# A change to a kernel

A Trainium2 kernel in Tile for eight cores. Each change is traced through the code before it is run; then its result is given, and at the end why.

## The inputs

From the reference program:

~~~python
D_MODEL = 2048
BATCH = 1
SEQ = 512
DEPTH = 1
N_MIXERS = 3
PLE_DIM = 256
D_FF = 4 * D_MODEL
CHUNK = 64
EPS = 1e-6
GLA_HEADS = 4
GLA_DK = D_MODEL // 2 // GLA_HEADS
GLA_DV = D_MODEL // GLA_HEADS
GLA_GATE_RANK = 16
GLA_GATE_NORM = 16.0
HGRN_EXPAND = 128
HGRN_HEADS = D_MODEL // HGRN_EXPAND
HGRN_DK = HGRN_EXPAND
HGRN_DV = D_MODEL // HGRN_HEADS
SSM_EXPAND = 2
SSM_DINNER = SSM_EXPAND * D_MODEL
SSM_HEADDIM = 64
SSM_HEADS = SSM_DINNER // SSM_HEADDIM
SSM_GROUPS = 8
SSM_STATE = 128
SSM_CONV = 4
SSM_CONV_DIM = SSM_DINNER + 2 * SSM_GROUPS * SSM_STATE
N_GLA = len(range(0, DEPTH, N_MIXERS))
N_HGRN = len(range(1, DEPTH, N_MIXERS))
N_SSM = len(range(2, DEPTH, N_MIXERS))
kernel_name = 'hybrid_gla_hgrn2_mamba2_trunk'
~~~

The reference program's inputs, by name, type and shape, before any split over the cores:

~~~text
x: bfloat16 [1, 512, 2048]
p: bfloat16 [1, 1, 512, 256]
norm_mix: bfloat16 [1, 2048]
norm_mlp: bfloat16 [1, 2048]
norm_ple: bfloat16 [1, 2048]
norm_final: bfloat16 [2048]
w_up: bfloat16 [1, 2048, 8192]
w_down: bfloat16 [1, 8192, 2048]
w_ple_proj: bfloat16 [1, 256, 2048]
w_ple_gate: bfloat16 [1, 2048, 2048]
gla_w_in: bfloat16 [1, 2048, 6160]
gla_w_gk2: bfloat16 [1, 16, 1024]
gla_b_gk: bfloat16 [1, 1024]
gla_gn: bfloat16 [1, 512]
gla_w_out: bfloat16 [1, 2048, 2048]
hgrn_lb_logits: bfloat16 [1, 2048]
hgrn_w_in: bfloat16 [0, 2048, 8192]
hgrn_gn: bfloat16 [0, 128]
hgrn_w_out: bfloat16 [0, 2048, 2048]
ssm_w_in: bfloat16 [0, 2048, 10304]
ssm_conv_w: bfloat16 [0, 4, 6144]
ssm_conv_b: bfloat16 [0, 6144]
ssm_dt_bias: bfloat16 [0, 64]
ssm_a_log: bfloat16 [0, 64]
ssm_d: bfloat16 [0, 64]
ssm_norm: bfloat16 [0, 4096]
ssm_w_out: bfloat16 [0, 4096, 2048]
~~~

## The kernel

This version passes the check below.

~~~python
import ml_dtypes
import numpy as np
from concourse import bass, mybir
from concourse.replica_groups import get_cc_xor_peer_info
BF = mybir.dt.bfloat16
F32 = mybir.dt.float32
I32 = mybir.dt.int32
U16 = mybir.dt.uint16
AF = mybir.ActivationFunctionType
OP = mybir.AluOpType
AX = mybir.AxisListType
G = [list(range(8))]
EPS = 1e-6
D = 2048
RC = (2.1893295583298267, -2.1917119826271994, 1.3154334852142027, -0.3130518062062385)
def input_shard_spec():
    c8 = ("core_a", "core_b", "hbm")
    return {
        "norm_mlp": (None, c8),
        "norm_ple": (None, c8),
        "norm_final": (c8,),
        "w_up": (None, None, c8),
        "w_down": (None, c8, None),
        "w_ple_proj": (None, None, c8),
        "w_ple_gate": (None, None, c8),
        "gla_w_gk2": (None, None, c8),
        "gla_b_gk": (None, c8),
        "gla_gn": (None, "hbm"),
        "gla_w_out": (None, None, c8),
    }
def _masks():
    s = np.arange(128)[:, None]
    t = np.arange(128)[None, :]
    out = np.zeros((128, 7, 128), np.float32)
    out[:, 0] = s == t
    for l in range(1, 8):
        same = (s >> l) == (t >> l)
        out[:, min(l, 5)] += same & (((s >> (l - 1)) & 1) == 0) & (((t >> (l - 1)) & 1) == 1)
    return out.reshape(128, 896).astype(ml_dtypes.bfloat16)
def _run(g):
    for _ in g:
        pass
def _mix(a, b, na, nb):
    da = db = False
    while not (da and db):
        for _ in range(na):
            if not da:
                da = next(a, StopIteration) is StopIteration
        for _ in range(nb):
            if not db:
                db = next(b, StopIteration) is StopIteration
def _take(g, n):
    for _ in range(n):
        next(g, None)
def kernel(tc, ins, outs):
    nc = tc.nc
    V, S, PE, PL, SY = nc.vector, nc.scalar, nc.tensor, nc.gpsimd, nc.sync
    out = outs[0]
    pid = SY.partition_id()
    x_in = ins["x"][0]
    w_in = ins["gla_w_in"][0].rearrange("(k p) n -> p k n", p=128)
    def kview(ap):
        return ap.rearrange("(k p) n -> p k n", p=128)
    identf_d = nc.inline_tensor(np.eye(128, dtype=np.float32), name="c_identf")
    ident_d = nc.inline_tensor(np.eye(128).astype(ml_dtypes.bfloat16), name="c_ident")
    masks_d = nc.inline_tensor(_masks(), name="c_masks")
    order = tc.manual_schedule()
    order.__enter__()
    with tc.sbuf_pool(name="per", bufs=1) as per, tc.psum_pool(name="ps", bufs=1) as psp:
        def psb():
            return psp.tile([128, 512], F32, name="big", tag="big", bufs=4)
        def pst(dt=BF):
            return psp.tile([128, 1024 if dt == BF else 512], dt, name="tr", tag="tr", bufs=2)
        def pss():
            return psp.tile([128, 512], F32, name="sm", tag="sm", bufs=2)
        def rsqrt_g(pool, ss, n, scale, nm, res, eps=EPS, parts=None):
            x = pool.tile([128, n], F32, name="nwx_" + nm, bufs=2)
            y = pool.tile([128, n], F32, name="nwy_" + nm, bufs=2)
            h = pool.tile([128, n], F32, name="nwh_" + nm, bufs=2)
            t = pool.tile([128, n], F32, name="nwt_" + nm, bufs=2)
            res.append(y)
            if parts is None:
                V.tensor_scalar(x[:], ss, scale, eps, OP.mult, OP.add)
            else:
                t8 = pool.tile([128, 8], F32, name="nw8_" + nm, bufs=2)
                V.scalar_tensor_tensor(t8[:], ss, scale, parts, OP.mult, OP.add, accum_out=x[:])
            yield
            V.tensor_scalar(y[:].bitcast(I32), x[:].bitcast(I32), -0.5, float(0x5F3759DF), OP.mult, OP.add)
            yield
            if n == 1:
                V.scalar_tensor_tensor(h[:], y[:], x[:], y[:], OP.mult, OP.mult)
            else:
                V.tensor_tensor(h[:], y[:], y[:], OP.mult)
                yield
                V.tensor_tensor(h[:], h[:], x[:], OP.mult)
            yield
            V.tensor_scalar(t[:], h[:], RC[3], RC[2], OP.mult, OP.add)
            yield
            V.tensor_tensor(t[:], t[:], h[:], OP.mult)
            yield
            V.scalar_tensor_tensor(t[:], t[:], RC[1], h[:], OP.add, OP.mult)
            yield
            V.scalar_tensor_tensor(y[:], t[:], RC[0], y[:], OP.add, OP.mult)
            yield
        def wait_for(late, early):
            tc.add_manual_dep(late.ins, early.ins.name, mybir.DependencyInfo(mybir.DependencyClass.Sync, mybir.DependencyReason.DATA),
                              reason="load order")
        wout = per.tile([128, 16, 256], BF, name="wout")
        wup = per.tile([128, 16, 1024], BF, name="wup")
        wple = per.tile([128, 2, 256], BF, name="wple")
        wdnA = per.tile([128, 4, 2048], BF, name="wdnA")
        og_r = per.tile([128, 16, 512], BF, name="og_r")
        hm_r = per.tile([128, 16, 512], BF, name="hm_r")
        at_r = per.tile([128, 1280], BF, name="at_r")
        ss1_r = per.tile([128, 2, 8, 2], F32, name="ss1_r")
        ss2_r = per.tile([128, 2, 8, 2], F32, name="ss2_r")
        ident = per.tile([128, 128], BF, name="ident")
        identf = per.tile([128, 128], F32, name="identf")
        eps8 = per.tile([128, 2, 8], F32, name="eps8")
        one_c = per.tile([128, 1], BF, name="one_c")
        nplc = per.tile([128, 2], F32, name="nplc")
        nv = per.tile([128, 16], F32, name="nv")
        gnh = per.tile([128, 2], F32, name="gnh")
        h1 = per.tile([128, 4, 256], F32, name="h1")
        xo = per.tile([128, 4, 256], BF, name="xo")
        r2 = per.tile([128, 2, 2], F32, name="r2")
        pleh = per.tile([128, 4, 256], F32, name="pleh")
        nfin = per.tile([128, 256], BF, name="nfin")
        nmlp = per.tile([128, 256], BF, name="nmlp")
        nple = per.tile([128, 256], BF, name="nple")
        p1_cm = tc.sbuf_pool(name="p1", bufs=1)
        p1 = p1_cm.__enter__()
        xT = p1.tile([128, 16, 512], BF, name="xT")
        wv = p1.tile([128, 16, 256], BF, name="wv")
        wlr = p1.tile([128, 16, 16], BF, name="wlr")
        wq = p1.tile([128, 16, 128], BF, name="wq")
        wk = p1.tile([128, 16, 128], BF, name="wk")
        wog = p1.tile([128, 16, 256], BF, name="wog")
        pin = p1.tile([128, 4, 256], BF, name="pin")
        wgk = p1.tile([16, 128], BF, name="wgk")
        masks = p1.tile([128, 7, 128], BF, name="masks")
        nrows = p1.tile([16, 128], BF, name="nrows")
        nrow2 = p1.tile([5, 128], BF, name="nrow2")
        ones_f = p1.tile([128, 256], F32, name="ones_f")
        nbgk = p1.tile([128, 1], F32, name="nbgk")
        ssx = p1.tile([128, 4], F32, name="ssx")
        v = p1.tile([128, 4, 256], BF, name="v")
        Rb = p1.tile([128, 512], F32, name="Rb")
        Bc = p1.tile([128, 512], F32, name="Bc")
        kT = p1.tile([128, 512], BF, name="kT")
        qT = p1.tile([128, 512], BF, name="qT")
        og = p1.tile([128, 2, 512], BF, name="og")
        atp = p1.tile([128, 1280], BF, name="atp")
        att = p1.tile([128, 1280], BF, name="att")
        p1a_cm = tc.sbuf_pool(name="p1a", bufs=1)
        p1a = p1a_cm.__enter__()
        xs = [p1a.tile([128, 2048], BF, name=f"xs{t}") if t < 2 else p1.tile([128, 2048], BF, name=f"xs{t}") for t in range(4)]
        pT = xs[2][:, 0:1024].rearrange("p (c t) -> p c t", c=2)
        wu = kview(ins["w_up"][0])
        wd = kview(ins["w_down"][0])
        wg = kview(ins["w_ple_gate"][0])
        S.dma_start(out=nrows[:], in_=ins["norm_mix"][0].rearrange("(k p) -> k p", p=128))
        SY.dma_start(out=ident[:], in_=ident_d[:])
        for tb in range(2):
            SY.dma_start(out=xs[tb][:], in_=x_in[tb * 128:(tb + 1) * 128, :])
        SY.dma_start(out=wlr[:], in_=w_in[:, :, 6144:6160])
        SY.dma_start(out=nrow2[0:2, :], in_=ins["gla_gn"][0].rearrange("(k p) -> k p", p=128))
        SY.dma_start(out=nrow2[2:3, :], in_=ins["gla_b_gk"][:, :])
        SY.dma_start(out=nrow2[3:5, :], in_=ins["norm_ple"][0].rearrange("(k p) -> k p", p=128))
        SY.dma_start(out=identf[:], in_=identf_d[:])
        SY.dma_start(out=wgk[:], in_=ins["gla_w_gk2"][0])
        SY.dma_start(out=wk[:], in_=w_in[:, :, bass.ds(pid * 128 + 1024, 128)])
        SY.dma_start(out=wq[:], in_=w_in[:, :, bass.ds(pid * 128, 128)])
        SY.dma_start(out=wog[:], in_=w_in[:, :, bass.ds(pid * 256 + 4096, 256)])
        SY.dma_start(out=masks[:].rearrange("p l t -> p (l t)"), in_=masks_d[:])
        SY.dma_start(out=wv[:], in_=w_in[:, :, bass.ds(pid * 256 + 2048, 256)])
        big = [SY.dma_start(out=xs[tb][:], in_=x_in[tb * 128:(tb + 1) * 128, :]) for tb in range(2, 4)]
        def load(dst, src, depth=2):
            d = SY.dma_start(out=dst, in_=src)
            if len(big) >= depth:
                wait_for(d, big[-depth])
            big.append(d)
        for j in range(4):
            load(wout[:, 4 * j:4 * j + 4, :], kview(ins["gla_w_out"][0])[:, 4 * j:4 * j + 4, :], 3)
            if j == 1:
                load(xo[:], x_in.rearrange("(b p) d -> p b d", p=128)[:, :, bass.ds(pid * 256, 256)], 3)
        load(nmlp[:], ins["norm_mlp"][0].unsqueeze(0).to_broadcast([128, 256]), 3)
        def load_up(mp):
            for j in range(4):
                load(wup[:, 4 * j:4 * j + 4, mp * 256:(mp + 1) * 256], wu[:, 4 * j:4 * j + 4, mp * 256:(mp + 1) * 256], 3)
        load_up(0)
        load(pin[:], ins["p"][0, 0].rearrange("(b p) d -> p b d", p=128), 3)
        load(wple[:], kview(ins["w_ple_proj"][0]), 3)
        def late_loads(mark):
            first = len(big)
            for mp in range(1, 4):
                load_up(mp)
            for i in range(first, first + 3):
                wait_for(big[i], mark)
            load(nple[:], ins["norm_ple"][0].unsqueeze(0).to_broadcast([128, 256]))
            load(nfin[:], ins["norm_final"][:].unsqueeze(0).to_broadcast([128, 256]))
        wz = p1a.tile([128, 512], BF, name="wz")
        wz2 = p1a.tile([128, 8], BF, name="wz2")
        V.memset(wz[:], 0.0)
        V.memset(one_c[:], 1.0)
        V.memset(eps8[:, 0, :], EPS / 8)
        V.memset(eps8[:, 1, :], EPS / 2)
        V.memset(ones_f[:], 1.0)
        S.activation(wz2[:], wz[:, 0:8], AF.Square)
        dum = per.tile([128, 1], F32, name="dum")
        def table(f):
            S.activation(dum[:], eps8[:, 0, 0:1], f)
        wps = psb()
        for i in range(8):
            PE.matmul(wps[:], wz[:, 0:128], wz[:], start=True, stop=True)
        tp0 = pst()
        PE.transpose(tp0[:, 0:16], nrows[:], ident[0:16, 0:16])
        V.tensor_copy(nv[:], tp0[:, 0:16])
        def vectors2():
            tp = pst()
            PE.transpose(tp[:, 0:5], nrow2[:], ident[0:5, 0:5])
            V.tensor_scalar(nbgk[:], tp[:, 2:3], -1.0, None, OP.mult)
            V.tensor_scalar(gnh[:], tp[:, 0:2], 0.5, None, OP.mult)
            V.tensor_copy(nplc[:], tp[:, 3:5])
        rx = []
        rps_ = {}
        def hsl(h):
            return slice(256 * h, 256 * h + 256)
        def xt_group(tb, k0, n, tp, on_act=False, fill=None):
            ts = slice(tb * 128, (tb + 1) * 128)
            for kk in range(n):
                PE.transpose(tp[:, kk * 128:(kk + 1) * 128], xs[tb][:, (k0 + kk) * 128:(k0 + kk + 1) * 128], ident[:])
            if on_act:
                for kk in range(n):
                    S.activation(xT[:, k0 + kk, ts], tp[:, kk * 128:kk * 128 + 128], AF.Copy, scale=nv[:, k0 + kk:k0 + kk + 1])
            elif fill is None:
                V.tensor_tensor(xT[:, k0:k0 + n, ts], tp[:, 0:n * 128].rearrange("p (k t) -> p k t", t=128),
                                nv[:, k0:k0 + n].unsqueeze(2).to_broadcast([128, n, 128]), OP.mult)
            else:
                for kk in range(n):
                    V.tensor_scalar(xT[:, k0 + kk, ts], tp[:, kk * 128:kk * 128 + 128], nv[:, k0 + kk:k0 + kk + 1], None, OP.mult)
                    next(fill, None)
                _run(fill)
        def psbt():
            return psb()[:].bitcast(BF)
        def xsq(tb):
            S.activation(wdnA[:, 0, :], xs[tb][:], AF.Square, accum_out=ssx[:, tb:tb + 1])
        def rx_g(h):
            return rsqrt_g(p1, ssx[:, 2 * h:2 * h + 2], 2, 1.0 / D, "x", rx)
        vps = {}
        def lr_mm(h):
            lp = pss()
            for u in range(2):
                for k in range(16):
                    PE.matmul(lp[:, u * 16:(u + 1) * 16], xT[:, k, hsl(h)][:, u * 128:u * 128 + 128], wlr[:, k, :], start=(k == 0), stop=(k == 15))
            return lp
        def v_mm(h):
            vps[h] = psb()
            for u in range(2):
                for k in range(16):
                    PE.matmul(vps[h][:, u * 256:(u + 1) * 256], xT[:, k, hsl(h)][:, u * 128:u * 128 + 128], wv[:, k, :], start=(k == 0), stop=(k == 15))
                    if k % 2:
                        yield
        def rb(h):
            rps = pss()
            for u in range(2):
                dg = p1.tile([128, 128], F32, name="dg", bufs=2)
                V.tensor_scalar(dg[:], identf[:], rx[h][:, u:u + 1], None, OP.mult)
                PE.matmul(rps[:, u * 128:(u + 1) * 128], ones_f[:, 0:128], dg[:], start=True, stop=True)
            S.copy(Rb[:, hsl(h)], rps[:, 0:256])
        def v_evac(h, u, on_act):
            if on_act:
                S.activation(v[:, 2 * h + u, :], vps[h][:, u * 256:(u + 1) * 256], AF.Copy, scale=rx[h][:, u:u + 1])
            else:
                V.tensor_scalar(v[:, 2 * h + u, :], vps[h][:, u * 256:(u + 1) * 256], rx[h][:, u:u + 1], None, OP.mult)
        def gk1(h, lp):
            lr = p1.tile([128, 2, 16], BF, name="lr", bufs=2)
            for u in range(2):
                S.activation(lr[:, u, :], lp[:, u * 16:(u + 1) * 16], AF.Copy, scale=rx[h][:, u:u + 1])
            tp = pss()
            tv = tp[:].bitcast(BF)
            for u in range(2):
                PE.transpose(tv[0:16, u * 128:(u + 1) * 128], lr[:, u, :], ident[:])
            lrT = p1.tile([16, 256], BF, name="lrT", bufs=1)
            S.copy(lrT[:], tv[0:16, 0:256])
            return lrT
        def decay_subs0(h):
            hs = hsl(h)
            dt_ = p1b.tile([128, 4, 256], F32, name="dt_", bufs=1)
            e = p1b.tile([128, 4, 256], BF, name="e", bufs=4)
            for i in range(4):
                L = 2 << i
                H = L // 2
                n = 256 // L
                Bv = Bc[:, hs].rearrange("p (n l) -> p n l", l=L)
                dv = dt_[:, i, :].rearrange("p (n l) -> p n l", l=L)
                mid = Bv[:, :, H - 1:H].to_broadcast([128, n, H])
                V.tensor_tensor(dv[:, :, 0:H], Bv[:, :, 0:H], mid, OP.subtract)
                yield
                V.tensor_tensor(dv[:, :, H:L], mid, Bv[:, :, H:L], OP.subtract)
                yield
                E_[h, i + 1] = e[:, i, :]
                if i % 2:
                    S.activation(e[:, i - 1:i + 1, :], dt_[:, i - 1:i + 1, :], AF.Exp, scale=1.0 / 16.0)
        def gk2(h, lrT):
            zp = pss()
            PE.matmul(zp[:, 0:256], wgk[:], lrT[:], start=True, stop=True)
            sp = p1.tile([128, 256], F32, name="sp", bufs=1)
            S.activation(sp[:], zp[:, 0:256], AF.Softplus, bias=nbgk[:], scale=-1.0)
            return sp
        def gk3(h, sp):
            V.tensor_tensor_scan(Bc[:, hsl(h)], ones_f[:], sp[:], 0.0, OP.mult, OP.add)
            nb = p1b.tile([128, 3], F32, name="nb", bufs=2)
            V.tensor_scalar(nb[:, 0:2], Bc[:, 256 * h + 127:256 * h + 256:128], -1.0 / 16.0, None, OP.mult)
            V.tensor_scalar(nb[:, 2:3], Bc[:, 256 * h + 127:256 * h + 128], 1.0 / 16.0, None, OP.mult)
            nb_[h] = nb
        def mm_fm(h, w, j, ps, c):
            for k in range(16):
                PE.matmul(ps[:, c:c + 256], w[:, k, j * 128:(j + 1) * 128], xT[:, k, hsl(h)], start=(k == 0), stop=(k == 15))
                yield
        def og_mm(h, gp):
            for j in range(2):
                yield from mm_fm(h, wog, j, gp, j * 256)
        def kq_evac(h, ps, dst, sc):
            V.scalar_tensor_tensor(dst[:, hsl(h)], ps[:, 0:256], sc, Rb[:, hsl(h)], OP.mult, OP.mult)
        og_ = {}
        def og_gt(h, gp):
            gt = p1b.tile([128, 2, 256], F32, name="gt", bufs=1)
            og_[h] = gt
            V.tensor_tensor(gt[:], gp[:].rearrange("p (j t) -> p j t", j=2), Rb[:, hsl(h)].unsqueeze(1).to_broadcast([128, 2, 256]), OP.mult)
        def og_fin(h):
            gt = og_[h]
            th = p1b.tile([128, 2, 256], F32, name="th", bufs=1)
            S.activation(th[:], gt[:], AF.Tanh, scale=0.5)
            V.scalar_tensor_tensor(og[:, :, hsl(h)], th[:], 1.0, gt[:], OP.add, OP.mult)
        E_ = {}
        nb_ = {}
        def decay1(h):
            hs = hsl(h)
            dt_ = p1b.tile([128, 3, 256], F32, name="dtp", bufs=1)
            e = p1b.tile([128, 4, 256], BF, name="e", bufs=4)
            for i in range(3):
                L = 32 << i
                H = L // 2
                n = 256 // L
                Bv = Bc[:, hs].rearrange("p (n l) -> p n l", l=L)
                dv = dt_[:, i, :].rearrange("p (n l) -> p n l", l=L)
                mid = Bv[:, :, H - 1:H].to_broadcast([128, n, H])
                PL.tensor_tensor(dv[:, :, 0:H], Bv[:, :, 0:H], mid, OP.subtract)
                PL.tensor_tensor(dv[:, :, H:L], mid, Bv[:, :, H:L], OP.subtract)
            for i in range(4):
                E_[h, 5 + i] = e[:, i, :]
            nb = nb_[h]
            B = Bc[:, hs]
            S.activation(e[:, 0:3, :], dt_[:, 0:3, :], AF.Exp, scale=1.0 / 16.0)
            S.activation(e[:, 3, 0:128], B[:, 0:128], AF.Exp, scale=1.0 / 16.0, bias=nb[:, 0:1])
            S.activation(e[:, 3, 128:256], B[:, 128:256], AF.Exp, scale=-1.0 / 16.0, bias=nb[:, 2:3])
            e9 = p1b.tile([128, 256], BF, name=f"e9{h}")
            if h == 0:
                S.activation(e9[:], B, AF.Exp, scale=1.0 / 16.0, bias=nb[:, 1:2])
            else:
                S.activation(e9[:], B, AF.Exp, scale=-1.0 / 16.0)
            E_[h, 9] = e9
        X_ = {}
        def halves(h, l, src, side):
            L = 1 << l
            H = L // 2
            vw = [a.rearrange("p (n l) -> p n l", l=L)[:, :, side * H:(side + 1) * H] for a in (X_[h, l][:], E_[h, l], src[:, hsl(h)])]
            return vw
        def att_k(h):
            for l in range(1, 9):
                X_[h, l] = p1b.tile([128, 256], BF, name="xl", bufs=8)
                a, b, c = halves(h, l, kT, 0)
                PL.tensor_tensor(a, b, c, OP.mult)
            if h == 1:
                X_[9, 0] = p1b.tile([128, 256], BF, name="x9k")
                PL.tensor_tensor(X_[9, 0][:], E_[0, 9][:], kT[:, 0:256], OP.mult)
        def att_g(h):
            hs = hsl(h)
            c0 = 384 * h
            ablk = atp[:, c0:c0 + 256].rearrange("p (b t) -> p b t", b=2)
            def qs(l):
                a, b, c = halves(h, l, qT, 1)
                V.tensor_tensor(a, b, c, OP.mult)
            def keep(pp, m):
                pv = pp[:, 0:256].rearrange("p (b t) -> p b t", b=2)
                mb = masks[:, m:m + 1, :].to_broadcast([128, 2, 128])
                if m == 0:
                    V.tensor_tensor(ablk, pv, mb, OP.mult)
                else:
                    V.copy_predicated(ablk, mb.bitcast(U16), pv)
            pend = None
            for l in range(0, 6):
                lt, rt, off = (kT, qT, 256 * h) if l == 0 else (X_[h, l], X_[h, l], 0)
                pp = pst(F32)
                for b in range(2):
                    o_ = off + b * 128
                    PE.matmul(pp[:, b * 128:(b + 1) * 128], lt[:, o_:o_ + 128], rt[:, o_:o_ + 128], start=True, stop=True)
                if l == 0:
                    qs(1)
                qs(l + 2)
                if pend:
                    keep(*pend)
                pend = (pp, l)
                yield
            x6, x7, x8 = (X_[h, l] for l in (6, 7, 8))
            for b in range(2):
                for q in range(2):
                    o_ = b * 128 + q * 64
                    PE.matmul(pp[64 * q:64 * q + 32, o_ + 32:o_ + 64], x6[:, o_:o_ + 32], x6[:, o_ + 32:o_ + 64], start=True, stop=True)
            qs(8)
            yield
            for b in range(2):
                o_ = b * 128
                PE.matmul(pp[0:64, o_ + 64:o_ + 128], x7[:, o_:o_ + 64], x7[:, o_ + 64:o_ + 128], start=True, stop=True)
            pp8 = pst(F32)
            PE.matmul(pp8[:, 0:128], x8[:, 0:128], x8[:, 128:256], start=True, stop=True)
            S.copy(atp[:, c0 + 256:c0 + 384], pp8[:, 0:128])
            keep(pp, 5)
            yield
            if h == 1:
                x9k = X_[9, 0]
                x9q = p1b.tile([128, 256], BF, name="x9q")
                V.tensor_tensor(x9q[:], E_[1, 9][:], qT[:, 256:512], OP.mult)
                pp = pst(F32)
                for s in range(2):
                    PE.matmul(pp[:, s * 256:(s + 1) * 256], x9k[:, s * 128:(s + 1) * 128], x9q[:], start=True, stop=True)
                S.copy(atp[:, 768:1280], pp[:])
                yield
        def acs(h):
            return slice(0, 384) if h == 0 else slice(384, 1280)
        def send_att(h):
            cs = acs(h)
            for arm in tc.SwitchCoreId([mybir.EngineType.Pool], n=128):
                p = get_cc_xor_peer_info(int(arm.logical), 1)
                cc.remote_dma(at_r[:, cs], atp[:, cs], remote_sem=cc.sems[h], pid=p.peer_pid,
                              routing_id=p.peer_routing_id, dma_engine_mask=p.peer_dma_mask)
                cc.wait_inc(cc.sems[h], bin(p.peer_dma_mask).count("1"), acquire=[at_r[:, cs]])
        def att_sum(h):
            cs = acs(h)
            V.tensor_tensor(att[:, cs], atp[:, cs], at_r[:, cs], OP.add)
        sq_ = {}
        def o_mm(h):
            hs = hsl(h)
            c0 = 384 * h
            ob = p1b.tile([128, 2, 256], BF, name="ob", bufs=1)
            sq = p1b.tile([128, 2, 256], BF, name="sq", bufs=1)
            op = psb()
            sq_[h] = sq, op
            for j in range(2):
                js = slice(j * 128, (j + 1) * 128)
                for u in range(2):
                    tt = 2 * h + u
                    mm = [(v[:, tt, js], att[:, c0 + u * 128:c0 + u * 128 + 128])]
                    if u == 1:
                        mm.append((v[:, tt - 1, js], att[:, c0 + 256:c0 + 384]))
                    if h == 1:
                        for s in range(2):
                            mm.append((v[:, s, js], att[:, 768 + s * 256 + u * 128:768 + s * 256 + u * 128 + 128]))
                    for i, (a, b_) in enumerate(mm):
                        PE.matmul(op[:, j * 256 + u * 128:j * 256 + (u + 1) * 128], a, b_, start=(i == 0), stop=(i == len(mm) - 1))
            for j in range(2):
                V.scalar_tensor_tensor(ob[:, j, :], op[:, j * 256:(j + 1) * 256], gnh[:, j:j + 1], og[:, j, hs], OP.mult, OP.mult)
            inc = cc.remote_dma_broadcast_einops(
                og_r[:].rearrange("p (r c) t -> p r c t", r=8)[:, :, :, hs], ob[:], remote_sem=cc.sems[2 + h], repeat="R p c t -> S p R c t")
            cc.wait_inc(cc.sems[2 + h], inc, acquire=[og_r[:, :, hs]])
        def o_ss(h):
            sq, op = sq_[h]
            S.activation(sq[:].rearrange("p j t -> p (j t)"), op[:], AF.Square)
            yield
            sp_ = pss()
            for u in range(2):
                for j in range(2):
                    PE.matmul(sp_[:, u:u + 1], sq[:, j, u * 128:(u + 1) * 128], one_c[:], start=(j == 0), stop=(j == 1))
            ssb = p1b.tile([128, 2], F32, name="ssb", bufs=2)
            V.tensor_copy(ssb[:], sp_[:, 0:2])
            inc = cc.remote_dma_broadcast_einops(ss1_r[:, h], ssb[:], remote_sem=cc.sems[4 + h], repeat="R p c -> S p R c")
            cc.wait_inc(cc.sems[4 + h], inc, acquire=[ss1_r[:, h]])
        rh = {}
        def rh_g(h):
            sr = per.tile([128, 4, 2], F32, name="sr", bufs=2)
            sv = ss1_r[:, h].rearrange("p (a b) c -> p a b c", b=2)
            V.tensor_tensor(sr[:], sv[:, :, 0, :], sv[:, :, 1, :], OP.add)
            rh[h] = []
            yield from rsqrt_g(per, sr[:].rearrange("p a c -> p (a c)"), 8, 1.0 / 512.0, "h", rh[h])
        hT_ = {}
        def wout_g(h):
            hT = per.tile([128, 2, 256], BF, name="hT", bufs=2)
            ssc = per.tile([128, 2], F32, name="ssc", bufs=2)
            hT_[h] = (hT, ssc)
            tp = pss()
            tpv = tp[:].bitcast(BF)
            def scaled(u, tb):
                hb = per.tile([128, 256], BF, name="hb", bufs=2)
                V.tensor_tensor(hb[:], h1[:, tb, :], nmlp[:], OP.mult)
                jk = per.tile([128, 256], BF, name="jk", bufs=1)
                S.activation(jk[:], h1[:, tb, :], AF.Square, accum_out=ssc[:, u:u + 1])
                return hb
            def turned(u, hb):
                for c in range(2):
                    PE.transpose(tpv[:, c * 256 + u * 128:c * 256 + u * 128 + 128], hb[:, c * 128:(c + 1) * 128], ident[:])
            for u in range(2):
                tb = 2 * h + u
                for hp in range(2):
                    ps = psb()
                    for w in range(2):
                        hd = 2 * hp + w
                        for k in range(4):
                            PE.matmul(ps[:, w * 256:(w + 1) * 256], og_r[:, 4 * hd + k, tb * 128:(tb + 1) * 128], wout[:, 4 * hd + k, :], start=(k == 0), stop=(k == 3))
                            yield
                    if u == 1 and hp == 1:
                        turned(0, hb)
                    for w in range(2):
                        hd = 2 * hp + w
                        V.scalar_tensor_tensor(h1[:, tb, :], ps[:, w * 256:(w + 1) * 256], rh[h][0][:, 2 * hd + u:2 * hd + u + 1],
                                               xo[:, tb, :] if hd == 0 else h1[:, tb, :], OP.mult, OP.add)
                hb = scaled(u, tb)
            yield
            turned(1, hb)
            V.tensor_copy(hT[:].rearrange("p c t -> p (c t)"), tpv[:, 0:512])
        def send_h1(h):
            hT, ssc = hT_[h]
            hs = hsl(h)
            inc = cc.remote_dma_broadcast_einops(
                hm_r[:].rearrange("p (r c) t -> p r c t", r=8)[:, :, :, hs], hT[:], remote_sem=cc.sems[6 + h], repeat="R p c t -> S p R c t")
            cc.wait_inc(cc.sems[6 + h], inc, acquire=[hm_r[:, :, hs]])
            inc = cc.remote_dma_broadcast_einops(ss2_r[:, h], ssc[:], remote_sem=cc.sems[8 + h], repeat="R p c -> S p R c")
            cc.wait_inc(cc.sems[8 + h], inc, acquire=[ss2_r[:, h]])
        def ple_all():
            for c in range(2):
                tp = psbt()
                for tb in range(4):
                    PE.transpose(tp[:, tb * 128:(tb + 1) * 128], pin[:, tb, c * 128:(c + 1) * 128], ident[:])
                S.copy(pT[:, c, :], tp[:, 0:512])
                yield
        def ple_mm():
            for tb in range(4):
                pp = pss()
                for c in range(2):
                    PE.matmul(pp[:, 0:256], pT[:, c, tb * 128:(tb + 1) * 128], wple[:, c, :], start=(c == 0), stop=(c == 1))
                S.activation(pleh[:, tb, :], pp[:, 0:256], AF.Copy, scale=0.5)
                yield
        def up_g(h, mps):
            hs = hsl(h)
            for mp in mps:
                up = psb()
                for u in range(2):
                    m = 2 * mp + u
                    for k in range(16):
                        PE.matmul(up[:, u * 256:(u + 1) * 256], wup[:, k, m * 128:(m + 1) * 128], hm_r[:, k, hs], start=(k == 0), stop=(k == 15))
                        yield
                p2, aT = late
                rl = p2.tile([128, 512], F32, name="rl", bufs=2)
                S.activation(rl[:], up[:], AF.Relu)
                V.tensor_tensor(aT[:, 2 * mp:2 * mp + 2, hs], rl[:].rearrange("p (u t) -> p u t", u=2), up[:].rearrange("p (u t) -> p u t", u=2), OP.mult)
        late = []
        cc_cm = tc.collective(replica_groups=G, shared_outs=[og_r[:], hm_r[:], ss1_r[:], ss2_r[:], at_r[:]], sems=10)
        cc = cc_cm.__enter__()
        xsq(0)
        xsq(1)
        xt_group(0, 0, 8, pst())
        xt_group(0, 8, 8, pst())
        xt_group(1, 0, 8, psbt())
        xt_group(1, 8, 4, psbt(), on_act=True)
        xt_group(1, 12, 4, psbt(), fill=rx_g(0))
        table(AF.Softplus)
        vectors2()
        p1a_cm.__exit__(None, None, None)
        p1b_cm = tc.sbuf_pool(name="p1b", bufs=1, reuse_waits="tile")
        p1b = p1b_cm.__enter__()
        def gates(h, k, between=None):
            lp = lr_mm(h)
            _take(k, 5)
            lrT = gk1(h, lp)
            _take(k, 2)
            sp = gk2(h, lrT)
            if between:
                next(between)
            rb(h)
            table(AF.Exp)
            gk3(h, sp)
            _take(k, 3)
            if between:
                _run(between)
            _run(k)
        def kq_rest(h, kp, r):
            qp = psb()
            _run(mm_fm(h, wq, 0, qp, 0))
            d = decay_subs0(h)
            _take(d, 4)
            kq_evac(h, kp, kT, 1.0)
            if h == 1:
                late_loads(S.copy(dum[:], nb_[1][:, 0:1]))
            _mix(d, r, 1, 1)
            decay1(h)
            att_k(h)
            kq_evac(h, qp, qT, 1.0 / 16.0)
        kp = psb()
        gates(0, mm_fm(0, wk, 0, kp, 0))
        kq_rest(0, kp, iter(()))
        gp = psb()
        go = og_mm(0, gp)
        at = att_g(0)
        _take(go, 3)
        for n in (4, 3, 3, 3, 3, 3, 2, 2):
            _take(at, 1)
            _take(go, n)
        _run(at)
        send_att(0)
        xsq(2)
        _run(go)
        og_gt(0, gp)
        xt_group(2, 0, 8, pst())
        xt_group(2, 8, 8, psbt())
        og_fin(0)
        vm = v_mm(0)
        _take(vm, 8)
        xsq(3)
        v_evac(0, 0, True)
        att_sum(0)
        xt_group(3, 8, 8, pst(), on_act=True)
        xt_group(3, 0, 8, psbt(), fill=rx_g(1))
        _run(vm)
        v_evac(0, 1, True)
        table(AF.Softplus)
        kp = psb()
        k = mm_fm(1, wk, 0, kp, 0)
        _take(k, 5)
        o_mm(0)
        oss = o_ss(0)
        gates(1, k, oss)
        kq_rest(1, kp, rh_g(0))
        vm = v_mm(1)
        w = wout_g(0)
        at = att_g(1)
        pl = ple_all()
        pm = ple_mm()
        _take(w, 9)
        _take(vm, 3)
        for i in range(6):
            _take(at, 1)
            _take(w, 4)
            _take(vm, 1)
            if i in (1, 2):
                _take(pl, 1)
            if i in (3, 4):
                _take(pm, 2)
        _take(at, 1)
        _take(vm, 3)
        _run(w)
        send_h1(0)
        for _ in range(4):
            _take(at, 1)
            _take(vm, 2)
        send_att(1)
        _run(vm)
        v_evac(1, 0, True)
        v_evac(1, 1, True)
        gp = psb()
        go = og_mm(1, gp)
        _run(go)
        att_sum(1)
        og_gt(1, gp)
        og_fin(1)
        u0 = up_g(0, range(4))
        _take(u0, 16)
        o_mm(1)
        oss = o_ss(1)
        next(oss)
        _take(u0, 14)
        _run(oss)
        p1b_cm.__exit__(None, None, None)
        p1_cm.__exit__(None, None, None)
        with tc.sbuf_pool(name="p2", bufs=1, reuse_waits="tile") as p2:
            wdnB = p2.tile([128, 4, 2048], BF, name="wdnB")
            wgate = p2.tile([128, 16, 256], BF, name="wgate")
            aT = p2.tile([128, 8, 512], BF, name="aT")
            a2a_r = [p2.tile([128, 8, 256], BF, name=f"a2a_r{t}") for t in range(4)]
            h2_r = [p2.tile([128, 16, 128], BF, name=f"h2_r{t}") for t in range(4)]
            f_r = [og_r[:, 4 * t:4 * t + 4, :].rearrange("p a (b f) -> p (a b) f", f=256) for t in range(4)]
            ss3_r = p2.tile([128, 4, 8], F32, name="ss3_r")
            ss4_r = p2.tile([128, 4, 8], F32, name="ss4_r")
            late += [p2, aT]
            _take(u0, 34)
            w = wout_g(1)
            _take(w, 1)
            _run(rh_g(1))
            _take(w, 32)
            _take(u0, 16)
            _run(w)
            send_h1(1)
            cc_cm.__exit__(None, None, None)
            _run(u0)
            mark = S.copy(r2[:, 0, :], ss1_r[:, 0, 0, :])
            first = len(big)
            for j in range(4):
                load(wdnA[:, j, :], wd[:, j, :], 2)
            wait_for(big[first], mark)
            for j in range(4):
                load(wdnB[:, j, :], wd[:, 4 + j, :], 2)
            for j in range(2):
                load(wgate[:, 8 * j:8 * j + 8, :], wg[:, 8 * j:8 * j + 8, :], 2)
            for t in range(4):
                PL.memset(f_r[t], 0.0)
            PL.memset(ss4_r[:], 0.0)
            c2_cm = tc.collective(replica_groups=G, shared_outs=[t[:] for t in a2a_r + h2_r] + [og_r[:], ss3_r[:], ss4_r[:]], sems=21)
            c2 = c2_cm.__enter__()
            _run(up_g(1, range(4)))
            r2s = p2.tile([128, 2, 2], F32, name="r2s")
            V.tensor_reduce(r2s[:], ss2_r[:].rearrange("p h r c -> p h c r"), AX.X, OP.add)
            V.tensor_scalar(r2s[:], r2s[:], 1.0 / D, EPS, OP.mult, OP.add)
            V.reciprocal(r2[:], r2s[:])
            h2s = [p2.tile([128, 256], F32, name=f"h2_{t}") for t in range(4)]
            def down(tb):
                ts = slice(tb * 128, (tb + 1) * 128)
                rr = r2[:, tb // 2, tb % 2:tb % 2 + 1]
                ds_ = p2.tile([128, 2048], BF, name="ds_", bufs=2)
                for n in range(4):
                    dp = psb()
                    for k in range(8):
                        w = wdnA[:, k, n * 512:(n + 1) * 512] if k < 4 else wdnB[:, k - 4, n * 512:(n + 1) * 512]
                        PE.matmul(dp[:], aT[:, k, ts], w, start=(k == 0), stop=(k == 7))
                        yield
                    if n % 2:
                        S.activation(ds_[:, n * 512:(n + 1) * 512], dp[:], AF.Copy, scale=rr)
                    else:
                        V.tensor_scalar(ds_[:, n * 512:(n + 1) * 512], dp[:], rr, None, OP.mult)
                inc = c2.remote_dma_broadcast_einops(a2a_r[tb][:], ds_[:].rearrange("p (s f) -> p s f", s=8), remote_sem=c2.sems[5 * tb], rearrange="R p S f -> S p R f")
                c2.wait_inc(c2.sems[5 * tb], inc, acquire=[a2a_r[tb][:]])
            def h2_sum(tb):
                hq = pss()
                for r in range(8):
                    PE.matmul(hq[:, 0:256], ident[:], a2a_r[tb][:, r, :], start=(r == 0), stop=(r == 7))
                V.tensor_tensor(h2s[tb][:], hq[:, 0:256], h1[:, tb, :], OP.add)
                hb = p2.tile([128, 256], BF, name="hb2", bufs=2)
                V.tensor_tensor(hb[:], h2s[tb][:], nple[:], OP.mult)
                jk = p2.tile([128, 256], BF, name="jk2", bufs=2)
                ss3 = p2.tile([128, 1], F32, name="ss3", bufs=2)
                S.activation(jk[:], h2s[tb][:], AF.Square, accum_out=ss3[:])
                yield
                tp = pst()
                for c in range(2):
                    PE.transpose(tp[:, c * 128:(c + 1) * 128], hb[:, c * 128:(c + 1) * 128], ident[:])
                hg = p2.tile([128, 2, 128], BF, name="hg", bufs=2)
                V.tensor_copy(hg[:].rearrange("p c t -> p (c t)"), tp[:, 0:256])
                inc = c2.remote_dma_broadcast_einops(h2_r[tb][:].rearrange("p (r c) t -> p r c t", r=8), hg[:], remote_sem=c2.sems[5 * tb + 1], repeat="R p c t -> S p R c t")
                c2.wait_inc(c2.sems[5 * tb + 1], inc, acquire=[h2_r[tb][:]])
                inc = c2.remote_dma_broadcast_einops(ss3_r[:, tb, :].unsqueeze(2), ss3[:], remote_sem=c2.sems[5 * tb + 2], repeat="R p c -> S p R c")
                c2.wait_inc(c2.sems[5 * tb + 2], inc, acquire=[ss3_r[:, tb, :]])
            def gate_g(tb, gp):
                for i, k in enumerate([2 * r + c for c in range(2) for r in range(8)]):
                    PE.matmul(gp[:, 0:256], h2_r[tb][:, k, :], wgate[:, k, :], start=(i == 0), stop=(i == 15))
                    yield
            def h2_last(part, st={}):
                tb = 3
                if part == 0:
                    st["f"] = [psb(), pss()]
                    for c in range(2):
                        PE.matmul(st["f"][c][:, 0:128], h1[:, tb, c * 128:(c + 1) * 128], identf[:], start=True, stop=False)
                elif part == 1:
                    for c in range(2):
                        for r in range(8):
                            PE.matmul(st["f"][c][:, 0:128], a2a_r[tb][:, r, c * 128:(c + 1) * 128], ident[:], start=False, stop=(r == 7))
                    hg = [p2.tile([128, 128], BF, name=f"hgl{c}") for c in range(2)]
                    sqf = p2.tile([128, 256], BF, name="sqf")
                    st["sq"] = sqf
                    V.tensor_scalar(hg[0][:], st["f"][0][:, 0:128], nplc[:, 0:1], None, OP.mult)
                    S.activation(hg[1][:], st["f"][1][:, 0:128], AF.Copy, scale=nplc[:, 1:2])
                    for c in range(2):
                        sem = c2.sems[(16, 20)[c]]
                        dst = h2_r[tb][:].rearrange("p (r c) t -> p r c t", r=8)[:, :, c, :]
                        inc = c2.remote_dma_broadcast_einops(dst, hg[c][:], remote_sem=sem, repeat="R p t -> S p R t")
                        c2.wait_inc(sem, inc, acquire=[dst])
                    for c in range(2):
                        S.activation(sqf[:, c * 128:(c + 1) * 128], st["f"][c][:, 0:128], AF.Square)
                else:
                    sp_ = pst(F32)
                    for c in range(2):
                        PE.matmul(sp_[:, 0:1], st["sq"][:, c * 128:(c + 1) * 128], one_c[:], start=(c == 0), stop=(c == 1))
                    ss3 = p2.tile([128, 1], F32, name="ss3l")
                    V.tensor_copy(ss3[:], sp_[:, 0:1])
                    inc = c2.remote_dma_broadcast_einops(ss3_r[:, tb, :].unsqueeze(2), ss3[:], remote_sem=c2.sems[5 * tb + 2], repeat="R p c -> S p R c")
                    c2.wait_inc(c2.sems[5 * tb + 2], inc, acquire=[ss3_r[:, tb, :]])
                    hq = pss()
                    for r in range(8):
                        PE.matmul(hq[:, 0:256], ident[:], a2a_r[tb][:, r, :], start=(r == 0), stop=(r == 7))
                    V.tensor_tensor(h2s[tb][:], hq[:, 0:256], h1[:, tb, :], OP.add)
            r3, r4 = {}, {}
            def gate_r(tb):
                r3[tb] = []
                return rsqrt_g(p2, ss3_r[:, tb, :], 1, 4.0 / D, "3", r3[tb], parts=eps8[:, 1, :])
            def gate_post(tb, gp, eng):
                sg = p2.tile([128, 256], F32, name="sg", bufs=2)
                S.activation(sg[:], gp[:, 0:256], AF.Tanh, scale=r3[tb][0][:])
                V.scalar_tensor_tensor(sg[:], sg[:], 1.0, pleh[:, tb, :], OP.add, OP.mult)
                eng.tensor_tensor(sg[:], sg[:], h2s[tb][:], OP.add)
                jk = p2.tile([128, 256], BF, name="jk2", bufs=2)
                S.activation(jk[:], sg[:], AF.Square, accum_out=ss4_r[:, tb, 0:1])
                eng.tensor_tensor(f_r[tb][:, 0, :], sg[:], nfin[:], OP.mult)
            def send_f(tb):
                for arm in tc.SwitchCoreId([mybir.EngineType.Pool], n=128):
                    me = int(arm.logical)
                    r = me % 8
                    if r:
                        p = get_cc_xor_peer_info(me, r)
                        kw = dict(pid=p.peer_pid, routing_id=p.peer_routing_id, dma_engine_mask=p.peer_dma_mask)
                        c2.remote_dma(ss4_r[:, tb, r:r + 1], ss4_r[:, tb, 0:1], remote_sem=c2.sems[5 * tb + 4], **kw)
                        c2.remote_dma(f_r[tb][:, r, :], f_r[tb][:, 0, :], remote_sem=c2.sems[5 * tb + 3], **kw)
                    else:
                        n = sum(bin(get_cc_xor_peer_info(me ^ s, s).peer_dma_mask).count("1") for s in range(1, 8))
                        c2.wait_inc(c2.sems[5 * tb + 4], n, acquire=[ss4_r[:, tb, :]])
                        c2.wait_inc(c2.sems[5 * tb + 3], n, acquire=[f_r[tb]])
            def final_r(tb):
                r4[tb] = []
                return rsqrt_g(p2, ss4_r[:, tb, :], 1, 1.0 / D, "4", r4[tb], parts=eps8[:, 0, :])
            def final(tb):
                res = f_r[tb].rearrange("p r f -> p (r f)")
                for j in range(2):
                    V.tensor_scalar(res[:, j * 1024:(j + 1) * 1024], res[:, j * 1024:(j + 1) * 1024], r4[tb][0][:], None, OP.mult)
                    (SY, S)[j].dma_start(out=out[0, tb * 128:(tb + 1) * 128, j * 1024:(j + 1) * 1024], in_=res[:, j * 1024:(j + 1) * 1024])
            _run(down(0))
            for t in (1, 2, 3):
                g = down(t)
                _take(g, 17)
                if t == 3:
                    _run(final_r(0))
                    final(0)
                s = h2_sum(t - 1)
                next(s)
                _take(g, 5)
                _run(s)
                _run(g)
                if t == 2:
                    _run(gate_r(0))
                    gp = psb()
                    _run(gate_g(0, gp))
                    gate_post(0, gp, PL)
                    send_f(0)
            gp1, gp2, gp3 = psb(), psb(), psb()
            _run(gate_g(1, gp1))
            _mix(gate_r(1), gate_r(2), 1, 1)
            h2_last(0)
            g = gate_g(2, gp2)
            _take(g, 12)
            gate_post(1, gp1, V)
            send_f(1)
            h2_last(1)
            _run(g)
            h2_last(2)
            gate_post(2, gp2, V)
            send_f(2)
            _run(gate_g(3, gp3))
            _mix(final_r(1), gate_r(3), 1, 1)
            _run(final_r(2))
            gate_post(3, gp3, V)
            send_f(3)
            final(1)
            final(2)
            _run(final_r(3))
            final(3)
            c2_cm.__exit__(None, None, None)
    order.__exit__(None, None, None)
~~~

## The check

Each version is built for the chip and then run in the instruction-level simulator with its race detector on. The run must end, and the outputs must be finite and agree with the reference within bounds. A version can fail by a data race, a semaphore race, a deadlock, NaN or inf, wrong values, a read of memory that it has not written, or a refusal by the build. The simulator fills memory that was never written with NaN and refuses most reads of bytes that still belong to an earlier tile. Tile gives a tile its slot at its first write; tiles of one tag take their slots in the order in which the code first writes them, while other ready work may be reordered; a deadlock over slots is found when the kernel is built.

## Change 1, to the kernel above

~~~diff
--- before.py
+++ after.py
@@ -56,7 +56,6 @@
     nc = tc.nc
     V, S, PE, PL, SY = nc.vector, nc.scalar, nc.tensor, nc.gpsimd, nc.sync
     out = outs[0]
-    pid = SY.partition_id()
     x_in = ins["x"][0]
     w_in = ins["gla_w_in"][0].rearrange("(k p) n -> p k n", p=128)
     def kview(ap):
@@ -159,10 +158,13 @@
         wu = kview(ins["w_up"][0])
         wd = kview(ins["w_down"][0])
         wg = kview(ins["w_ple_gate"][0])
+        S.dma_start(out=ident[:], in_=ident_d[:])
         S.dma_start(out=nrows[:], in_=ins["norm_mix"][0].rearrange("(k p) -> k p", p=128))
-        SY.dma_start(out=ident[:], in_=ident_d[:])
         for tb in range(2):
-            SY.dma_start(out=xs[tb][:], in_=x_in[tb * 128:(tb + 1) * 128, :])
+            for o in range(2 - tb):
+                cs_ = slice(o * 1024, 2048 if tb else (o + 1) * 1024)
+                SY.dma_start(out=xs[tb][:, cs_], in_=x_in[tb * 128:(tb + 1) * 128, cs_])
+        pid = SY.partition_id()
         SY.dma_start(out=wlr[:], in_=w_in[:, :, 6144:6160])
         SY.dma_start(out=nrow2[0:2, :], in_=ins["gla_gn"][0].rearrange("(k p) -> k p", p=128))
         SY.dma_start(out=nrow2[2:3, :], in_=ins["gla_b_gk"][:, :])
@@ -210,9 +212,11 @@
         dum = per.tile([128, 1], F32, name="dum")
         def table(f):
             S.activation(dum[:], eps8[:, 0, 0:1], f)
-        wps = psb()
-        for i in range(8):
-            PE.matmul(wps[:], wz[:, 0:128], wz[:], start=True, stop=True)
+        def warm(n, a):
+            wps = psb()
+            for _ in range(n):
+                PE.matmul(wps[:], a[:, 0:128], a, start=True, stop=True)
+        warm(6, wz[:])
         tp0 = pst()
         PE.transpose(tp0[:, 0:16], nrows[:], ident[0:16, 0:16])
         V.tensor_copy(nv[:], tp0[:, 0:16])
@@ -565,12 +569,15 @@
         xt_group(1, 12, 4, psbt(), fill=rx_g(0))
         table(AF.Softplus)
         vectors2()
+        warm(3, wz[:])
         p1a_cm.__exit__(None, None, None)
         p1b_cm = tc.sbuf_pool(name="p1b", bufs=1, reuse_waits="tile")
         p1b = p1b_cm.__enter__()
         def gates(h, k, between=None):
             lp = lr_mm(h)
             _take(k, 5)
+            if h == 0:
+                warm(1, xT[:, 0, :])
             lrT = gk1(h, lp)
             _take(k, 2)
             sp = gk2(h, lrT)
@@ -676,7 +683,8 @@
             wgate = p2.tile([128, 16, 256], BF, name="wgate")
             aT = p2.tile([128, 8, 512], BF, name="aT")
             a2a_r = [p2.tile([128, 8, 256], BF, name=f"a2a_r{t}") for t in range(4)]
-            h2_r = [p2.tile([128, 16, 128], BF, name=f"h2_r{t}") for t in range(4)]
+            h2_r = [p2.tile([128, 16, 128], BF, name=f"h2_r{t}") for t in range(3)]
+            h2_l = [p2.tile([128, 8, 128], BF, name=f"h2_l{c}") for c in range(2)]
             f_r = [og_r[:, 4 * t:4 * t + 4, :].rearrange("p a (b f) -> p (a b) f", f=256) for t in range(4)]
             ss3_r = p2.tile([128, 4, 8], F32, name="ss3_r")
             ss4_r = p2.tile([128, 4, 8], F32, name="ss4_r")
@@ -703,7 +711,7 @@
             for t in range(4):
                 PL.memset(f_r[t], 0.0)
             PL.memset(ss4_r[:], 0.0)
-            c2_cm = tc.collective(replica_groups=G, shared_outs=[t[:] for t in a2a_r + h2_r] + [og_r[:], ss3_r[:], ss4_r[:]], sems=21)
+            c2_cm = tc.collective(replica_groups=G, shared_outs=[t[:] for t in a2a_r + h2_r + h2_l] + [og_r[:], ss3_r[:], ss4_r[:]], sems=21)
             c2 = c2_cm.__enter__()
             _run(up_g(1, range(4)))
             r2s = p2.tile([128, 2, 2], F32, name="r2s")
@@ -715,16 +723,16 @@
                 ts = slice(tb * 128, (tb + 1) * 128)
                 rr = r2[:, tb // 2, tb % 2:tb % 2 + 1]
                 ds_ = p2.tile([128, 2048], BF, name="ds_", bufs=2)
-                for n in range(4):
+                for n, (o, m) in enumerate([(0, 512), (512, 512), (1024, 512)] + ([(1536, 512)] if tb < 3 else [(1536, 256), (1792, 256)])):
                     dp = psb()
                     for k in range(8):
-                        w = wdnA[:, k, n * 512:(n + 1) * 512] if k < 4 else wdnB[:, k - 4, n * 512:(n + 1) * 512]
-                        PE.matmul(dp[:], aT[:, k, ts], w, start=(k == 0), stop=(k == 7))
+                        w = wdnA[:, k, o:o + m] if k < 4 else wdnB[:, k - 4, o:o + m]
+                        PE.matmul(dp[:, 0:m], aT[:, k, ts], w, start=(k == 0), stop=(k == 7))
                         yield
                     if n % 2:
-                        S.activation(ds_[:, n * 512:(n + 1) * 512], dp[:], AF.Copy, scale=rr)
+                        S.activation(ds_[:, o:o + m], dp[:, 0:m], AF.Copy, scale=rr)
                     else:
-                        V.tensor_scalar(ds_[:, n * 512:(n + 1) * 512], dp[:], rr, None, OP.mult)
+                        V.tensor_scalar(ds_[:, o:o + m], dp[:, 0:m], rr, None, OP.mult)
                 inc = c2.remote_dma_broadcast_einops(a2a_r[tb][:], ds_[:].rearrange("p (s f) -> p s f", s=8), remote_sem=c2.sems[5 * tb], rearrange="R p S f -> S p R f")
                 c2.wait_inc(c2.sems[5 * tb], inc, acquire=[a2a_r[tb][:]])
             def h2_sum(tb):
@@ -749,7 +757,7 @@
                 c2.wait_inc(c2.sems[5 * tb + 2], inc, acquire=[ss3_r[:, tb, :]])
             def gate_g(tb, gp):
                 for i, k in enumerate([2 * r + c for c in range(2) for r in range(8)]):
-                    PE.matmul(gp[:, 0:256], h2_r[tb][:, k, :], wgate[:, k, :], start=(i == 0), stop=(i == 15))
+                    PE.matmul(gp[:, 0:256], h2_r[tb][:, k, :] if tb < 3 else h2_l[k % 2][:, k // 2, :], wgate[:, k, :], start=(i == 0), stop=(i == 15))
                     yield
             def h2_last(part, st={}):
                 tb = 3
@@ -768,7 +776,7 @@
                     S.activation(hg[1][:], st["f"][1][:, 0:128], AF.Copy, scale=nplc[:, 1:2])
                     for c in range(2):
                         sem = c2.sems[(16, 20)[c]]
-                        dst = h2_r[tb][:].rearrange("p (r c) t -> p r c t", r=8)[:, :, c, :]
+                        dst = h2_l[c][:]
                         inc = c2.remote_dma_broadcast_einops(dst, hg[c][:], remote_sem=sem, repeat="R p t -> S p R t")
                         c2.wait_inc(sem, inc, acquire=[dst])
                     for c in range(2):
@@ -789,11 +797,14 @@
             def gate_r(tb):
                 r3[tb] = []
                 return rsqrt_g(p2, ss3_r[:, tb, :], 1, 4.0 / D, "3", r3[tb], parts=eps8[:, 1, :])
-            def gate_post(tb, gp, eng):
+            def gate_post(tb, gp, eng, gaps=iter(()), after=iter(())):
                 sg = p2.tile([128, 256], F32, name="sg", bufs=2)
                 S.activation(sg[:], gp[:, 0:256], AF.Tanh, scale=r3[tb][0][:])
                 V.scalar_tensor_tensor(sg[:], sg[:], 1.0, pleh[:, tb, :], OP.add, OP.mult)
+                _take(gaps, 1)
                 eng.tensor_tensor(sg[:], sg[:], h2s[tb][:], OP.add)
+                _take(gaps, 1)
+                _run(after)
                 jk = p2.tile([128, 256], BF, name="jk2", bufs=2)
                 S.activation(jk[:], sg[:], AF.Square, accum_out=ss4_r[:, tb, 0:1])
                 eng.tensor_tensor(f_r[tb][:, 0, :], sg[:], nfin[:], OP.mult)
@@ -841,22 +852,25 @@
             _mix(gate_r(1), gate_r(2), 1, 1)
             h2_last(0)
             g = gate_g(2, gp2)
-            _take(g, 12)
+            _take(g, 9)
             gate_post(1, gp1, V)
-            send_f(1)
             h2_last(1)
             _run(g)
             h2_last(2)
-            gate_post(2, gp2, V)
+            send_f(1)
+            gate_post(2, gp2, V, after=gate_r(3))
             send_f(2)
             _run(gate_g(3, gp3))
-            _mix(final_r(1), gate_r(3), 1, 1)
-            _run(final_r(2))
-            gate_post(3, gp3, V)
+            c = final_r(1)
+            _take(c, 3)
+            gate_post(3, gp3, V, gaps=c)
             send_f(3)
+            _run(c)
             final(1)
+            c, d = final_r(2), final_r(3)
+            _take(c, 4)
+            _mix(c, d, 1, 1)
             final(2)
-            _run(final_r(3))
             final(3)
             c2_cm.__exit__(None, None, None)
     order.__exit__(None, None, None)
~~~

### Trace

1. The hunks in order.
 - `pid = SY.partition_id()` moves below the `xs` loads.
 - `ident` loads on the S queue. `xs[0]` loads in two column halves and `xs[1]` in one piece.
 - The warm-up matmuls become `warm(n, a)`, which takes one `big` PSUM tile per call and multiplies `a[:, 0:128]` by all of `a`. It is called with `wz[:]` twice (6 and 3 matmuls), and once in `gates(0, ...)` with `xT[:, 0, :]`.
 - `h2_r` has three tiles. `h2_l[0..1]`, each [128, 8, 128] BF, replace the fourth in `shared_outs`, `gate_g` and `h2_last`.
 - `down(3)` splits its last 512 columns into two groups of 256.
 - `gate_post` gains `gaps` and `after`.
 - The tail order changes: `send_f(1)` comes later, `gate_r(3)` runs inside `gate_post(2)`, `final_r(1)` runs inside `gate_post(3)`, and `final_r(2)` and `final_r(3)` are mixed.

2. Does any use of `pid` precede its new place? The first `bass.ds(pid * 128 + 1024, 128)` is in the `wk` load, after `wlr` and the `nrow2` loads, and the definition is now just before `wlr`. Nothing earlier uses it.

3. Do the split loads cover `xs`? For tb=0, `range(2)` gives o=0 with slice(0, 1024) and o=1 with slice(1024, 2048). For tb=1, `range(1)` gives o=0 and slice(0, 2048). All 2048 columns of both tiles are written, and source and destination use the same `cs_`. The transposes read those columns, and Tile tracks the write before the read. `ident` still has one writer, whichever queue issues it.

4. `warm(6, wz[:])`: `wz` is [128, 512], set in full by `V.memset(wz[:], 0.0)`. The output `wps[:]` is [128, 512] F32, 2048 bytes, which is one bank. Nobody reads it. `warm(3, wz[:])` stands before `p1a_cm.__exit__`, so `wz` still owns its bytes. The tag `big` has four slots. The three `psbt()` tiles ahead of this call have readers already in the code, so the next slot frees.

5. `warm(1, xT[:, 0, :])` runs inside `gates(0, ...)`. `xT` is [128, 16, 512], so `a` is [128, 512], token columns 0..511 of k=0. The stationary operand is columns 0..127. The moving operand is columns 0..511, because the call passes `a` whole: `PE.matmul(wps[:], a[:, 0:128], a, ...)`.
 Who has written those columns by then? `xt_group` writes `xT[:, k0 + kk, ts]` or `xT[:, k0:k0 + n, ts]`, with `ts = slice(tb * 128, (tb + 1) * 128)`. Before `gates(0, ...)` the calls are tb=0 (k 0..7, 8..15) and tb=1 (k 0..7, 8..11, 12..15). For k=0 that writes columns 0..127 and 128..255.
 Columns 256..383 come from `xt_group(2, 0, 8, pst())` and 384..511 from `xt_group(3, 0, 8, psbt(), fill=rx_g(1))`. Both stand after `kq_rest(0, ...)`, after `att_g(0)` and after `send_att(0)`.

6. Could something else have put values there, or could the schedule move those writes ahead? `xT` is a bufs=1 tile of `p1`, the first pool opened after `per`. No DMA or memset names `xT`; `lr_mm(0)`, `v_mm(0)` and `mm_fm(0, ...)` read only through `hsl(0)`, columns 0..255. The later writes depend on work placed behind this matmul, and a write after this read in the code is ordered behind the read by Tile's dependency tracking. So the moving operand covers 256 columns × 2 bytes = 512 bytes per partition that hold only the never-written fill. This holds on every core and every schedule.

7. Does the unused result make the read harmless? `wps` has no reader, and the slot's next user begins with `start=True` or a transpose, so no output value would come from it. The check, however, names a read of memory that the kernel has not written as a failure in itself. The fill is NaN, and the product of columns 256..511 is NaN in PSUM as well. The read comes first, at the operand, before that result.

8. PSUM in that place: `kp` was taken before `gates(0, ...)` and holds 5 of its 16 accumulating matmuls when `warm` starts a group. The warm tile has its own slot of `big`, hence its own bank. The Trainium skill's PSUM page says a first matmul clears written-bits over the whole bank containing its output and only that bank, so the open group in `kp` keeps its bits.

9. `h2_l`: the sum of sizes is 2 × 8 × 128 × 2 = 4096 bytes, equal to the removed `h2_r[3]`, 16 × 128 × 2 = 4096. `gate_g(3)` with k = 2r+c reads `h2_l[k % 2][:, k // 2, :]`, that is `h2_l[c][:, r, :]`. `h2_last(1)` sends `hg[c]` into `h2_l[c][:]` over R = 0..7 with semaphores 16 and 20. k=0 gives h2_l[0] row 0, k=9 gives h2_l[1] row 4, k=15 gives h2_l[1] row 7. The names agree, and `h2_sum` runs only for t-1 = 0, 1, 2, so no `h2_r[3]` is indexed.

10. `down(3)`: offsets 0, 512, 1024, 1536, 1792 with widths 512, 512, 512, 256, 256 cover 2048. It makes 40 yields; 17, then 5, then the rest are run. Each evacuation reads `dp[:, 0:m]`, which the eight matmuls wrote.

11. The tail: `rsqrt_g` with n=1 yields seven times. `final_r(1)` takes three steps, two more through `gaps`, then `_run(c)` before `final(1)`, so `r4[1]` is complete when read. `nwy_4` has two slots: `final_r(2)` reuses that of block 0, whose `final(0)` is past, and `final_r(3)` that of block 1, after `final(1)`. `gate_r(3)` inside `gate_post(2)` takes the slot of `gate_r(1)`, last read in `gate_post(1)`, earlier. `ss3_r[:, 3, :]` is sent by `h2_last(2)` on every core before that.

12. `send_f(1)` moved behind `h2_last(2)`: it reads `f_r[1][:, 0, :]` and `ss4_r[:, 1, 0:1]`, written in `gate_post(1)`. Its semaphores 8 and 9 are its own, and `final_r(1)` still stands after it. No cycle appears: nothing that `h2_last` waits for needs block 1's final columns.

13. Weighing: the tail, `h2_l` and the split loads close. The new read in step 5 does not: a moving operand 512 columns wide over a tile of which 256 columns are written. It is certain and occurs early, before any other new access except the loads and the `wz` warm-ups. The version is expected to be stopped for reading unwritten memory; a report worded as NaN on the way is the lesser possibility, and a pass would need the checker to ignore a product that nobody reads.

Verdict before the run: it reads memory that it has not written, or goes out of bounds (chance of passing: 8 in 100).

### Result

The version read memory that it had not written, or went out of bounds.

~~~text
concourse.bass_interp.WorkerFailure: Worker process crashed during simulation: 1 (exit code 1), 2 (exit code 1), 3 (exit code 1), 4 (exit code 1), 5 (exit code 1), 6 (exit code 1), 7 (exit code 1), 8 (exit code 1)
Worker 1 raised RuntimeError: Attempt to read data for sbuf tensor xT_128 (id: 29) accessed memory that's partially uninitialized
(The other workers' errors are in this exception's `raised`, and on stderr.)
~~~

## Trying a fix

Step 5 of the trace found this fault. The `xT_128` of the message is the tile `xT`, and "partially uninitialized" fits `warm(1, xT[:, 0, :])`, whose moving operand spans 512 columns with only 0..255 written. The repair must supply an operand already written in full: `xT[:, 0, 0:256]`, with the output cut to match.

~~~diff
--- before.py
+++ after.py
@@ -216,5 +216,5 @@
             wps = psb()
             for _ in range(n):
-                PE.matmul(wps[:], a[:, 0:128], a, start=True, stop=True)
+                PE.matmul(wps[:, 0:a.shape[1]], a[:, 0:128], a, start=True, stop=True)
         warm(6, wz[:])
         tp0 = pst()
@@ -578,5 +578,5 @@
             _take(k, 5)
             if h == 0:
-                warm(1, xT[:, 0, :])
+                warm(1, xT[:, 0, 0:256])
             lrT = gk1(h, lp)
             _take(k, 2)
~~~

Columns 0..255 of `xT[:, 0, :]` are written by the `xt_group` calls for blocks 0 and 1 before `gates(0, ...)`, so the warm-up reads only written bytes. The output becomes 256 columns wide there and stays 512 for `wz`. The width rests on `a.shape[1]` of a sliced operand, a small risk. The larger one is a second fault that the early stop hid, in the reordered tail or around `h2_l`, where the trace found none. Chance of passing: 85 in 100.

The patched version passed the check.

The run confirms that the 256-column operand is fully written and that `a.shape[1]` is accepted; it shows no hidden second fault. The patched version was not run on a chip. The patch cures the fault: the unwritten columns are no longer read. It gives up half the width of that one warm-up matmul; `warm(2, xT[:, 0, 0:256])` would keep its total of streamed columns. Both hunks ran together, so neither is proven alone.

## Why change 1 failed

The rule is the check's own: a matmul's read of memory that the kernel has not written fails, whether or not the result is used. Before the change the warm-up matmuls used only `wz`, which a memset fills, and the reads of `xT` in `gates(0, ...)` went through `hsl(0)`.

No output value changes: the code never reads `wps`, and the next user of its slot begins with `start=True` or a transpose.

On a chip. Only the checker objects to this; by the code and the pages no harm to the result on a chip follows (not run).

The trace in hindsight. The forecast before the run was right. Step 5 decided it, by setting the 512-column operand against the two token blocks written so far; step 6 closed the escape of a reordered write.

One phrase in step 6 is loose: the PSUM pool `ps` opens between `per` and `p1`, so `p1` is the first SBUF pool after `per`, not the first pool. The argument does not change.

The result settles the question that step 7 asked and step 13 left a little open: an unused product does not excuse the read, and the refusal came at the operand, not as NaN. Step 4's claim that a `big` slot frees was argued from readers placed earlier, not counted slot by slot. The patched version keeps the tail, `h2_l` and the split loads of the change, so what steps 3 and 9 to 12 closed also passes there.

To carry over. When a dummy warm-up matmul borrows a live tile as its operand, check that every column it reads, stationary or moving, has been written by that point in the code, since a tile filled in token blocks may be only half written even though the matmul's result is never read.
